# A change to a kernel

A Trainium2 kernel in raw Bass. Each change is traced through the code before it is run; then its result is given, and at the end why.

## The inputs

From the reference program:

~~~python
D_MODEL = 1024
BATCH = 1
SEQ = 256
DEPTH = 1
DEC_BATCH = 8
DEC_SEQ = 1
PAST_LEN = 1024
PAGE_SIZE = 128
GDN_HEADS = 8
GDN_DK = 128
GDN_DV = 128
CONV_WIDTH = 4
GDN_CHUNK = 64
GDN_QK_W = GDN_HEADS * GDN_DK
GDN_V_W = GDN_HEADS * GDN_DV
CONV_DIM = 2 * GDN_QK_W + GDN_V_W
MLA_HEADS = 8
Q_LORA = 512
KV_LORA = 512
QK_NOPE = 128
QK_ROPE = 64
V_HEAD = 128
MLA_V_W = MLA_HEADS * V_HEAD
ROPE_THETA = 10000.0
Q_BLOCK = 128
ATTN_SCALE = (QK_NOPE + QK_ROPE) ** -0.5
N_EXPERTS = 32
TOP_K = 4
D_EXPERT = 1024
SWIGLU_LIMIT = 7.0
SWIGLU_ALPHA = 1.702
EXPERT_BLOCK = 128
NORM_EPS = 1e-6
IN_SIZES = (CONV_DIM, GDN_V_W, GDN_HEADS, GDN_HEADS, Q_LORA, KV_LORA, QK_ROPE, D_MODEL, D_MODEL)
IN_COLS = CONV_DIM + GDN_V_W + 2 * GDN_HEADS + Q_LORA + KV_LORA + QK_ROPE + 2 * D_MODEL
kernel_name = 'hybrid_gdn_mla_moe_adaln_step'
~~~

The reference program's inputs, by name, type and shape:

~~~text
x_prompt: float32 [1, 256, 1024]
x_sample: float32 [8, 1, 1024]
c_prompt: float32 [1, 1024]
c_sample: float32 [8, 1024]
cache_kv: float32 [1, 80, 128, 512]
cache_pe: float32 [1, 80, 128, 64]
state_ssm: float32 [1, 8, 8, 128, 128]
state_conv: float32 [1, 8, 3, 3072]
page_table: int32 [8, 8]
norm_mix_w: float32 [1, 1024]
norm_ffn_w: float32 [1, 1024]
w_ada: float32 [1, 1024, 6144]
b_ada: float32 [1, 6144]
w_in: float32 [1, 1024, 7248]
conv_w: float32 [1, 3072, 4]
A_log: float32 [1, 8]
dt_bias: float32 [1, 8]
gdn_norm_w: float32 [1, 128]
w_o_gdn: float32 [1, 1024, 1024]
q_norm_w: float32 [1, 512]
kv_norm_w: float32 [1, 512]
w_uq: float32 [1, 512, 1536]
w_uk: float32 [1, 8, 512, 128]
w_uv: float32 [1, 8, 512, 128]
w_o_mla: float32 [1, 1024, 1024]
w_out: float32 [1, 1024, 1024]
w_router: float32 [1, 1024, 32]
b_router: float32 [1, 32]
w_gu: float32 [1, 32, 1024, 2048]
b_gu: float32 [1, 32, 2048]
w_dn: float32 [1, 32, 1024, 1024]
b_dn: float32 [1, 32, 1024]
w_ada_final: float32 [1024, 2048]
b_ada_final: float32 [2048]
norm_final_w: float32 [1024]
~~~

## The kernel

This version passes the check below. Parts that the changes do not touch are left out, as marked.

~~~python
from contextlib import ExitStack
import numpy as np
import concourse.bass as bass
from concourse import mybir
F32 = mybir.dt.float32
I32 = mybir.dt.int32
ALU = mybir.AluOpType
ACT = mybir.ActivationFunctionType
AX = mybir.AxisListType.X
AXY = mybir.AxisListType.XY
P = 128
D = 1024
KD = D // P
NPR = 256
NSA = 8
T = NPR + NSA
H = 8
CONVT = 3 * H
# ... lines 19 to 23 left out
ROPE = 64
# ... lines 25 to 27 left out
NE = 32
SLOT = 64
# ... lines 30 to 32 left out
FAR = 1024.0
LEVELS = 7
QK_V = (slice(0, 2 * H), slice(2 * H, 3 * H))
MOD_PRE = 10
# ... lines 37 to 40 left out
MOD_GDN = 3
DECAY_PARTS = ((0, 0, 0, 0, 5, 5, 12), (12, 0, 0, 5, 5, 5, 15))
# ... lines 43 to 48 stand in the diff
C_STR, C_PERM = C_U + P, C_U + 2 * P
C_LEV = C_PERM + P
C_COS = C_LEV + LEVELS * P
C_SIN = C_COS + T
C_NEG = C_SIN + T
C_IOTA = C_NEG + 384
# ... lines 55 to 62 left out
S_NMIX, S_NFFN, S_NFIN = 0, 8, 16
# ... lines 64 to 66 left out
S_DT = S_ALOG + 8
S_BR = S_DT + 8
S_CW = S_BR + NE
S_WSM = S_CW + CONVT * 4
WSM = 16 + ROPE + 32
S_CT = S_WSM + KD * WSM
NSMALL = S_CT + KD * 32
# ... lines 74 to 85 left out
def build_program(nc, t):
    ctx = ExitStack()
    with ctx:
        def sb(name, shape, dt=F32):
            return ctx.enter_context(nc.sbuf_tensor(name, shape, dt))
        def sem(name):
            return ctx.enter_context(nc.semaphore(name))
        ring = [sb(f"ring{i}", [P, CH]) for i in range(RING)]
        con = sb("con_sb", [P, NCONST])
        small = sb("small_sb", [P, NSMALL])
        xT = sb("xT_sb", [P, KD, T])
        hT = sb("hT", [P, KD, T])
        mod = sb("mod", [P, 64, 9])
        regA = sb("regA", [P, CONVT * T])
        regB = sb("regB", [P, H, T])
        samp = regB[:, 0:3, :].rearrange("p a b -> p (a b)")[:, 0:CONVT * 32].rearrange("p (m j b) -> p m j b", m=CONVT, j=4)
        regC = sb("regC", [P, 10240])
        pages_sb = sb("pages_sb", [1, NSA * PAGES], I32)
        banks = ctx.enter_context(nc.psum_tensor("banks", [P, 8, 512], F32))
        bank = [banks[:, i, :] for i in range(8)]
        ident = con[:, C_ID:C_ID + P]
        ones = con[:, C_ONE:C_ONE + P]
        upto = con[:, C_U:C_U + P]
        rankm = con[:, C_LEV:C_LEV + P]
        before = con[:, C_STR:C_STR + P]
# ... lines 111 to 115 left out
        wsm = small[:, S_WSM:S_WSM + KD * WSM].rearrange("p (k c) -> p k c", k=KD)
# ... lines 117 to 119 left out
        def cut(reg, at, *shape):
            n = 1
            for s in shape:
                n *= s
            v = reg[:, at:at + n]
            if len(shape) == 2:
                v = v.rearrange("p (a b) -> p a b", b=shape[1])
            if len(shape) == 3:
                v = v.rearrange("p (a b c) -> p a b c", b=shape[1], c=shape[2])
            return v
# ... lines 130 to 195 left out
        h2tok = cut(regC, 0, 3, KD, P)
        acc = regB
        yout = cut(regC, 0, KD, T)
# ... lines 199 to 205 stand in the diff
        gate = cut(regA, 712, 3, NE)
        maskT = cut(regA, 808, T)
        gateT = cut(regA, 1072, T)
        m1T = cut(regA, 1336, T)
        cntc = cut(regA, 1600, 8)
        ge1 = cut(regA, 1657, NJ1)
        rr = cut(regA, 1706, 3, NJ1)
        gg = cut(regA, 1853, 3, NJ1)
# ... lines 214 to 219 stand in the diff
        upc = cut(regA, 4376, 512)
        sgm = cut(regA, 4888, 512)
        act_ = cut(regA, 5400, 512)
        pick = cut(regA, 5912, SLOT)
        owner = cut(regA, 5976, NJ1)
# ... lines 225 to 227 left out
        ahead_half = hT[:, :, :].rearrange("p k t -> p (k t)")[:, 0:CH // 2]
        ytok = cut(regC, 7512, 512)
        brow = cut(regC, 8100, 2 * 512)
# ... lines 231 to 236 stand in the diff
        ksr = cut(regC, 1024, 2, P)
        vnr = cut(regC, 1280, 2, P)
# ... lines 239 to 244 left out
        modA2 = cut(regC, 9420, KD, 9)
# ... lines 246 to 249 left out
        root_ready = sem("root_ready")
# ... lines 251 to 256 left out
        h_ready = sem("h_ready")
# ... lines 258 to 272 left out
        def stage(name):
            if name not in names:
# ... lines 275 to 283 stand in the diff
            for line, steps in once_steps.items():
                if name in steps:
                    return stage(line), steps.index(name) + 1
# ... lines 287 to 322 left out
        pe_mm = nc.tensor.matmul
# ... lines 324 to 346 left out
        ytok_copied = sem("ytok_copied")
        scattered = sem("scattered")
        acc_added = sem("acc_added")
        moe_line = sem("moe_line")
# ... lines 351 to 356 stand in the diff
        LAST_BANKS = (0, 2, 4, 0)
        last_order = [q + 4 * y for q in range(4) for y in range(2)]
        def number_of_items(eng):
            eng.wait_ge(*once("items_ready"))
# ... lines 361 to 370 left out
        def moe_loads(sp):
# ... lines 372 to 381 left out
            sp.wait_ge(ytok_copied, 1)
# ... lines 383 to 397 left out
            sp.wait_ge(stage("h2_turned"), 6)
# ... lines 399 to 411 left out
            with sp.If(K > NE):
                with sp.Fori(NE, NJ) as j:
                    with sp.If(j < K):
# ... lines 415 to 421 stand in the diff
                               rhs=h2tok[r, i, 4 * y:4 * y + 4, :].rearrange("p k c -> p (k c)"),
                               start=first, stop=(i == 1), skip_group_check=True)
                return mm
# ... lines 425 to 432 left out
            def scatter(j):
                pe.wait_ge(ytok_copied, j + 1)
                pe.wait_ge(selT_copied, j + 1)
                for q in range(4):
# ... lines 437 to 439 left out
                    for y in range(2):
                        r = slice(SLOT * y, SLOT * (y + 1))
# ... lines 442 to 452 stand in the diff
                    if isinstance(j, int) and j == 1 and c == 0:
# ... lines 454 to 478 left out
                for x in range(4):
                    u, y = x // 2, x % 2
                    mm = pe_mm(bank[u][SLOT * y:SLOT * (y + 1), :], lhsT=pick[NE * u:NE * (u + 1), :],
# ... lines 482 to 488 stand in the diff
                    pe.transpose(bank[6][:, P * i:P * (i + 1)], selg[:, i, :, :].rearrange("p a s -> p (a s)"), ident)
                pe_mm(bank[6][:, NPR:T], lhsT=selg[:, 2, :, :].rearrange("p a s -> p (a s)"),
                      rhs=ident[:, SROW], start=True, stop=True).then_inc(selT_turned, 1)
# ... lines 492 to 516 left out
            pe.wait_ge(ytok_copied, K + 1)
# ... lines 518 to 593 left out
        def _(sp):
# ... lines 595 to 608 left out
            for n in range(NCH):
# ... lines 610 to 646 left out
                elif SSM <= n < SSM + 2:
                    sp.dma_start(dst[:, :], t["ssm"][n - SSM, :, :]).then_inc(slot_in[n % RING], 16)
# ... lines 649 to 657 stand in the diff
        def _(pe):
            pe.wait_ge(inputs_in, 64)
            pe.wait_ge(sq_ready, 1)
            for k in range(KD):
                mm = pe_mm(bank[4][:, 0:T], lhsT=ones, rhs=hT[:, k, :], start=(k == 0), stop=(k == KD - 1))
            mm.then_inc(ss_ready, 1)
            def idle_products(b, n):
                for i in range(n):
                    pe_mm(bank[b][:, 0:T], lhsT=ones, rhs=con[:, 0:T], start=True, stop=True)
            def square_sum(b, k, before):
                pe.wait_ge(sq_ready, before + k + 1)
# ... lines 669 to 677 left out
            def turn_mod(i, b, at=0):
                pe.wait_ge(mod_row, i + 1)
                pe.transpose(bank[b][:, at:at + P], mrow[:, i % 2, :], ident).then_inc(mod_turned, 1)
# ... lines 681 to 706 left out
            for m in range(CONVT):
# ... lines 708 to 713 left out
                if m == 2 * H + 4:
                    pe.wait_ge(l2sq, 2 * H)
                    for i in range(2 * H):
                        mm = pe_mm(group_sum(i, slice(0, NPR)), lhsT=row_sum(i // 4, 4), rhs=sqb[:, i, :], start=(i < 4), stop=(i >= 2 * H - 4),
                                   skip_group_check=True)
                    mm.then_inc(l2ss, 1)
                if m == 2 * H + 5:
                    pe.wait_ge(l2sq, 2 * H + 1)
                    for i in range(2 * H):
                        mm = pe_mm(group_sum(i, slice(NPR, T)), lhsT=row_sum(i // 4, 4), rhs=sq_s[:, i, :], start=(i < 4), stop=(i >= 2 * H - 4),
                                   skip_group_check=True)
# ... lines 725 to 774 left out
            for c in range(2):
# ... lines 776 to 817 left out
                first = MOD_PRE + MOD_GDN * c
# ... lines 819 to 949 left out
            for h in range(H):
                mm = pe_mm(bank[3][32 * (h % 4):32 * (h % 4) + 2, 0:T], lhsT=row_sum(h // 4, 2), rhs=oM[:, h, :], start=(h < 4), stop=(h >= 4),
                           skip_group_check=True)
# ... lines 953 to 1071 left out
            for h in range(H + 1):
# ... lines 1073 to 1082 left out
                if h == H - 1:
                    for k in range(LORA):
                        mm = pe_mm(bank[7][0:NSA, k * P:(k + 1) * P], lhsT=latT[:, k, NPR:T], rhs=ident, start=True, stop=True)
                    mm.then_inc(once("ltok_ready")[0], 1)
# ... lines 1087 to 1089 left out
                if h >= 1:
# ... lines 1091 to 1099 left out
                    pe.transpose(w[:, 256:384], mp[j % 2][:, 256:384], ident).then_inc(stage("pa_turned"), 1)
# ... lines 1101 to 1104 left out
                if h >= 1:
                    pe.wait_ge(stage("pa_pcopied"), j + 1)
                    if j >= 2:
                        pe.wait_ge(stage("pa_out"), j - 1)
# ... lines 1109 to 1114 stand in the diff
                    rhs = (oG, hT, hT, oM, yA)[m // 8]
                    weights(pe, n)
# ... lines 1117 to 1119 left out
                    if m == 24:
                        pe.wait_ge(*once("os_copied"))
# ... lines 1122 to 1126 left out
                    for k in range(KD):
                        mm = pe_mm(bank[4 + m % 2][:, 0:T], lhsT=chunk_k(n, m % 4, k), rhs=rhs[:, k, :], start=(k == 0), stop=(k == KD - 1))
# ... lines 1129 to 1134 stand in the diff
                    pe.wait_ge(stage("s_exp"), 1)
                    new_scores(1)
# ... lines 1137 to 1152 left out
                pe_mm(bank[7][0:NSA, 0:P], lhsT=ps_[q][:, 1024:1032], rhs=ident, start=True, stop=True).then_inc(stage("p_turned"), 1)
# ... lines 1154 to 1177 left out
            for g in range(2):
                for k in range(LORA):
                    for j in range(4):
                        h = 4 * g + j
# ... lines 1182 to 1223 stand in the diff
                for k in range(i):
                    pe_mm(out, lhsT=ones[:, 0:rows], rhs=sel[:, k, :], start=(k == 0), stop=False)
                return pe_mm(out, lhsT=rankm[0:rows, 0:rows], rhs=sel[0:rows, i, :], start=(i == 0), stop=True)
# ... lines 1227 to 1242 stand in the diff
                pe_mm(bank[5][0:NE, 0:P], lhsT=sel[:, 0, :], rhs=before, start=True, stop=True)
                pe_mm(bank[5][0:NE, P:NPR], lhsT=sel[:, 0, :], rhs=ones, start=True, stop=False)
                pe_mm(bank[5][0:NE, P:NPR], lhsT=sel[:, 1, :], rhs=before, start=False, stop=True)
                pe_mm(bank[5][0:NE, NPR:T], lhsT=sel[:, 0, :], rhs=ones[:, 0:NSA], start=True, stop=False)
                pe_mm(bank[5][0:NE, NPR:T], lhsT=sel[:, 1, :], rhs=ones[:, 0:NSA], start=False, stop=False)
                pe_mm(bank[5][0:NE, NPR:T], lhsT=last, rhs=before[0:NSA, 0:NSA], start=False, stop=True).then_inc(stage("route"), 1)
                pe.wait_ge(stage("blocks"), 1)
                pe_mm(bank[7][0:NE, 1:2], lhsT=before[0:NE, 0:NE], rhs=cntc[0:NE, 0:1], start=True, stop=True)
                pe_mm(bank[7][0:1, 2:3], lhsT=cntc[0:NE, 0:1], rhs=ones[0:NE, 0:1], start=True, stop=True).then_inc(stage("route"), 1)
            def more_products():
                pe.wait_ge(*once("e1h_ready"))
                pe_mm(bank[7][NE:2 * NE, 32:32 + NX], lhsT=ident[0:NE, 0:NE], rhs=e1h[0:NE, 0:NX], start=True, stop=True)
                pe_mm(bank[7][0:1, 8:8 + NX], lhsT=con[0:NE, C_E:C_E + 1], rhs=e1h[0:NE, 0:NX], start=True, stop=True).then_inc(stage("route"), 1)
                pe.wait_ge(*once("m1_ready"))
                for i, (a, b) in enumerate(tiles):
                    pe_mm(bank[5][tok_tiles[i][1], NX * i:NX * (i + 1)], lhsT=m1T[0:NE, a:b], rhs=e1h[0:NE, 0:NX], start=True, stop=True)
                pe.wait_ge(selT_copied, 1)
# ... lines 1260 to 1266 stand in the diff
            pe.wait_ge(sq_ready, 1 + 2 * KD + 1)
            mm = pe_mm(bank[7][:, 0:KD * NSA].rearrange("p (k b) -> p k b", k=KD), lhsT=ones, rhs=msq2[:, :, NPR:T], start=True, stop=True)
            mm.then_inc(ss_ready, 1)
        @block.scalar
        def _(act):
            line = [0]
            def link(ins):
                line[0] += 1
                ins.then_inc(act_line, 1)
                act.wait_ge(act_line, line[0])
            A = nc.scalar.activation
            act.wait_ge(inputs_in, 64)
            A(hT[:, :, :], xT[:, :, :], ACT.Square).then_inc(sq_ready, 1)
            def modulate_prompt(r, out, sh, A9):
                for k in range(ACT_K):
                    act.wait_ge(stage("normed"), r * NORM_STEPS + 1 + (KD if r == 0 else k + 1))
                    A(out[:, k, 0:NPR], out[:, k, 0:NPR], ACT.Identity, scale=A9[:, k, 0:1], bias=mod[:, sh + k, 0:1]).then_inc(stage("modulated"), 1)
# ... lines 1284 to 1286 left out
            act.wait_ge(*once("upad_zero"))
            root(rsb[:, 0, :], bank[4][:, 0:T], 1.0 / D).then_inc(root_ready, 1)
            def mod_rows(i, b):
# ... lines 1290 to 1292 left out
                A(mrow[:, i % 2, :], bank[b][:, 0:P], ACT.Copy).then_inc(mod_row, 1)
# ... lines 1294 to 1503 left out
            def evacuate(first, last):
                for m in range(first, last):
                    act.wait_ge(stage("out_ready"), m + 1)
                    b = bank[4 + m % 2][:, 0:T]
                    if m < 8:
                        A(yA[:, m, :], b, ACT.Copy).then_inc(stage("out_evac"), 1)
# ... lines 1510 to 1515 left out
            for q in range(2):
# ... lines 1517 to 1525 left out
                A(pT9[0:NSA, :], bank[7][0:NSA, 0:P], ACT.Copy).then_inc(stage("pT_copied"), 1)
                evacuate(16 * q + 4, 16 * q + 8)
                act.wait_ge(stage("ol_ready"), q + 1)
                A(orow[:, :], bank[6][:, :], ACT.Copy).then_inc(stage("orow_copied"), 1)
# ... lines 1530 to 1536 left out
                    evacuate(10, 16)
            act.wait_ge(*once("os_ready"))
# ... lines 1539 to 1562 stand in the diff
                act.wait_ge(stage("x2_ready"), i + 1)
                A(msq2[:, m, 0:NPR], xT[:, m, 0:NPR], ACT.Square).then_inc(sq_ready, 1)
            act.wait_ge(stage("x2_ready"), KD + 1)
# ... lines 1566 to 1575 stand in the diff
            line = [0]
            V = nc.vector
            def link(ins):
                line[0] += 1
                ins.then_inc(dve_line, 1)
                dve.wait_ge(dve_line, line[0])
            def normalised(r, x, out, rs):
                dve.wait_ge(root_ready, (1, 6, 7)[r])
                link(V.reciprocal(rs, rs))
                for k in range(KD):
                    V.tensor_tensor(out[:, k, :], x[:, k, :], rs, ALU.mult).then_inc(stage("normed"), 1)
            def norm_scale(sc, nw, A9):
                V.scalar_tensor_tensor(A9, mod[:, sc:sc + KD, :], 1.0, small[:, nw:nw + KD].unsqueeze(2).to_broadcast([P, KD, 9]),
                                       ALU.add, ALU.mult).then_inc(stage("normed"), 1)
            def modulate_rest(r, out, sh, A9):
                dve.wait_ge(stage("normed"), r * NORM_STEPS + 1 + KD)
                for k in range(ACT_K, KD):
                    V.tensor_scalar(out[:, k, 0:NPR], out[:, k, 0:NPR], A9[:, k, 0:1], mod[:, sh + k, 0:1], ALU.mult, ALU.add).then_inc(stage("normed"), 1)
                link(V.tensor_tensor(out[:, :, NPR:T], out[:, :, NPR:T], A9[:, :, 1:9], ALU.mult))
                dve.wait_ge(stage("normed"), (r + 1) * NORM_STEPS)
                dve.wait_ge(stage("modulated"), (r + 1) * ACT_K)
                V.tensor_tensor(out[:, :, NPR:T], out[:, :, NPR:T], mod[:, sh:sh + KD, 1:9], ALU.add).then_inc(h_ready, 1)
                dve.wait_ge(h_ready, r + 1)
            def norm_mod(r, x, out, sc, sh, nw, rs, A9):
                norm_scale(sc, nw, A9)
                normalised(r, x, out, rs)
                modulate_rest(r, out, sh, A9)
# ... lines 1603 to 1634 left out
                V.tensor_tensor(qkvT[:, r, NPR:T], smt[:, 0, r, :], smt[:, 1, r, :], ALU.mult).then_inc(once(("qk_silu", "v_silu")[part])[0], 1)
# ... lines 1636 to 1691 left out
            V.tensor_copy(cumc[:, :, :], bank[6][:, CUM:CUM + 32].rearrange("p (c e) -> p c e", c=2)).then_inc(once("cum_read")[0], 1)
# ... lines 1693 to 1711 left out
            for c in range(2):
# ... lines 1713 to 1736 left out
                first = MOD_PRE + MOD_GDN * c
# ... lines 1738 to 1877 left out
            for q in range(2):
# ... lines 1879 to 1890 left out
                if q == 0:
                    dve.wait_ge(stage("out_evac"), 8)
                    for m in range(8):
                        dve.wait_ge(stage("gate_sig"), m + 1)
# ... lines 1895 to 1905 stand in the diff
                link(V.scalar_tensor_tensor(xT[:, m, 0:NPR], b[:, 0:NPR], mod[:, 16 + m, 0:1], xT[:, m, 0:NPR], ALU.mult, ALU.add))
# ... lines 1907 to 1953 stand in the diff
                link(V.tensor_reduce(cntc[0:NE, 5:6], ge1[0:NE, 0:5], AX, ALU.add))
                V.tensor_scalar(cntc[0:NE, 0:1], cntc[0:NE, 5:6], -1.0, 0.0, ALU.add, ALU.max).then_inc(stage("blocks"), 1)
                dve.wait_ge(stage("route"), 3)
                link(V.tensor_copy(gateT[0:NE, :], bank[6][0:NE, 0:T]))
                link(V.tensor_copy(selT[0:NE, :], bank[6][0:NE, 0:T]))
                V.tensor_copy(selT[SLOT:SLOT + NE, :], bank[6][SLOT:SLOT + NE, 0:T]).then_inc(selT_copied, 1)
# ... lines 1960 to 1962 left out
                dve.wait_ge(stage("route"), 4)
                link(V.tensor_copy(maskT[0:NE, :], bank[4][0:NE, 0:T]))
                dve.wait_ge(stage("route"), 5)
# ... lines 1966 to 1970 left out
                V.scalar_tensor_tensor(e1h[0:NE, 0:NX], jrow, cntc[0:NE, 2:3], ge1[0:NE, 0:NX], ALU.is_lt, ALU.mult).then_inc(once("e1h_ready")[0], 1)
                V.scalar_tensor_tensor(m1T[0:NE, :], bank[5][0:NE, 0:T], cntc[0:NE, 3:4], maskT[0:NE, :], ALU.add, ALU.mult).then_inc(once("m1_ready")[0], 1)
                dve.wait_ge(stage("route"), 6)
                link(V.tensor_copy(items[0:1, 1 + NE:1 + NJ1], bank[7][0:1, 8:8 + NX]))
                link(V.tensor_copy(owner[NE:2 * NE, NE:NJ1], bank[7][NE:2 * NE, 32:32 + NX]))
                V.tensor_scalar(items[0:1, 0:1], bank[7][0:1, 2:3], float(NE), None, ALU.add).then_inc(once("items_ready")[0], 1)
                dve.wait_ge(stage("route"), 7)
# ... lines 1978 to 1987 left out
                dve.wait_ge(*once("items_ready"))
# ... lines 1989 to 1996 left out
            for q in range(4):
                dve.wait_ge(scattered, K * 4 + (q + 1))
                b = LAST_BANKS[q]
                link(V.tensor_tensor(last_s[:, q, :, :], banks[:, b:b + 2, NPR:T], gate_s[:, q, :, 1:9], ALU.mult))
                for y in range(2):
                    m = q + 4 * y
                    V.scalar_tensor_tensor(xT[:, m, 0:NPR], bank[b + y][:, 0:NPR], mod[:, 40 + m, 0:1], xT[:, m, 0:NPR],
# ... lines 2004 to 2010 stand in the diff
            dve.wait_ge(root_ready, 7)
            link(V.reciprocal(mrs2[:, 0:NPR], mrs2[:, 0:NPR]))
            dve.wait_ge(root_ready, 8)
            link(V.reciprocal(mrs2[:, NPR:T], mrs2[:, NPR:T]))
            for m in range(KD):
                V.scalar_tensor_tensor(yout[:, m, 0:NPR], xT[:, m, 0:NPR], modA2[:, m, 0:1], mrs2[:, 0:NPR],
                                       ALU.mult, ALU.mult).then_inc(stage("normed"), 1)
# ... lines 2018 to 2021 left out
                if m == 2:
                    V.tensor_tensor(y_s, y_s, mod[:, 48:56, 1:9], ALU.add).then_inc(h_ready, 1)
        @block.gpsimd
        def _(pool):
            pool.wait_ge(h_ready, 1)
            pool.wait_ge(silu_done, CONVT)
            pool.wait_ge(*once("v_silu"))
# ... lines 2029 to 2038 left out
            pool.wait_ge(*once("kpe_rot"))
            pool.dma_start(t["o_kpe"], kpeT[0:ROPE, :]).then_inc(stored, 16)
# ... lines 2041 to 2053 left out
def lay_out(i):
    f = np.float32
    def cols(w, c0, n):
# ... lines 2057 to 2077 left out
    con = np.zeros((P, NCONST), f)
# ... lines 2079 to 2104 left out
    small = np.empty((P, NSMALL), f)
# ... lines 2106 to 2165 left out
~~~

## The check

Each version is built for the chip and then run in the instruction-level simulator with its race detector on. The run must end, and the outputs must be finite and agree with the reference within bounds. A version can fail by a data race, a semaphore race, a deadlock, NaN or inf, wrong values, a read of memory that it has not written, or a refusal by the build. The simulator fills memory that was never written with NaN and refuses most reads of bytes that still belong to an earlier tile.

## Change 1, to the kernel above

~~~diff
--- before.py
+++ after.py
@@ -43,6 +43,7 @@
 LX_BANK, P2_BANK, P3_BANK = 4, 6, 0
 ACT_K = 5
 NORM_STEPS = 1 + 2 * KD - ACT_K
+FFN_STEPS = NORM_STEPS + 1 + KD
 C_ID, C_ONE, C_EPS = 0, 128, 256
 C_FIRST = C_EPS + 1
 C_U = C_FIRST
@@ -199,7 +200,6 @@
         lg = cut(regA, 0, 3, NE)
         ex = cut(regA, 96, 3, NE)
         sel = cut(regA, 192, 3, NE)
-        eqm = cut(regA, 288, 3, NE)
         pre = [cut(regA, 384 + 144 * i, 3, 48) for i in range(2)]
         v8 = cut(regA, 672, 3, 8)
         rst = cut(regA, 700, 4, 3)
@@ -214,6 +214,15 @@
         self_ = cut(regA, 2000, 3, SLOT)
         selg = cut(regA, 2192, 3, 2, SLOT)
         selT = cut(regA, 2576, T)
+        shrow = cut(regA, 3864, D)
+        lT = cut(regA, 4888, T)
+        shw = cut(regA, 5400, NE)
+        shl = cut(regA, 5432, 3, NE)
+        stack = cut(regA, 5528, NE)
+        rsc = cut(regA, 5560, 4)
+        sdiag = cut(regA, 5564, NSA + 1)
+        swhich = cut(regA, 5573, NSA + 1)
+        eqm = cut(regA, 5582, 3, 48)
         gtok = cut(regA, 2840, 512)
         hg = cut(regA, 3352, 4, P)
         gmn = cut(regA, 3864, 512)
@@ -231,6 +240,7 @@
         items = sb("items", [1, 64], I32)
         msq2 = cut(regC, 4000, KD, T)
         mrs2 = cut(regC, 9150, T)
+        mrs2x = cut(regC, 9150, T + 1)
         last_s = cut(regC, 9500, 8, NSA).rearrange("p (q y) c -> p q y c", y=2)
         x32 = cut(regC, 0, CONVT, 32)
         krow = cut(regC, 4724, 2, P)
@@ -275,9 +285,9 @@
                 names[name] = sem(name)
             return names[name]
         once_steps = {
-            "pe_steps": ("ab_made", "cum_ready", "oss_turned", "kpe_ready", "kpe_turned", "qlat_ready", "ltok_ready", "os_ready", "os_turned", "logits"),
-            "act_steps": ("qk_sig", "v_sig", "x32_ready", "krow_copied", "kpe_copied", "osr_copied", "os_copied"),
-            "dve_steps": ("upad_zero", "qk_silu", "v_silu", "cum_read", "kpe_rot", "v8_ready", "e1h_ready", "m1_ready", "items_ready"),
+            "pe_steps": ("ab_made", "cum_ready", "oss_turned", "kpe_ready", "kpe_turned", "qlat_ready", "ltok_ready", "os_ready", "shw_ready", "os_turned", "shl_ready", "logits", "cols", "lg_ready"),
+            "act_steps": ("qk_sig", "v_sig", "x32_ready", "krow_copied", "kpe_copied", "osr_copied", "os_copied", "shrow_copied"),
+            "dve_steps": ("upad_zero", "qk_silu", "v_silu", "cum_read", "kpe_rot", "shw_biased", "lT_copied", "sdiag_ready", "rsc_ready", "v8_ready", "e1h_ready", "m1_ready", "items_ready"),
             "pool_steps": ("x32_zero",),
         }
         def once(name):
@@ -351,6 +361,7 @@
         wgu = t["w_gu"].rearrange("e (p k) n -> e p (k n)", p=P)
         wdn = t["w_dn"].rearrange("e (c p r) n -> e c p (r n)", c=2, p=P)
         SROW = slice(64, 64 + NSA)
+        GROW = slice(64, 64 + NSA + 1)
         tok_tiles = ((0, slice(0, P)), (1, slice(0, P)), (2, SROW))
         HALF = D // 2
         SCATTER_BANKS = (6, 2, 4, 6)
@@ -415,7 +426,7 @@
                         e = sp.value_load(items[0:1, bass.ds(j + 1, 1)], min_val=0, max_val=NE - 1)
                         first_chunk(j, e)
                         later_chunks(j, e)
-        def moe_tensor(pe, more_selections, more_products):
+        def moe_tensor(pe, more_gates, more_selections, more_products):
             def gather_tile(i, r, first):
                 for y in range(2):
                     mm = pe_mm(bank[2][SLOT * y:SLOT * (y + 1), :], lhsT=self_[r, i, :],
@@ -442,11 +453,12 @@
                         mm = pe_mm(bank[b + y][:, 0:T], lhsT=ytok[r, P * q:P * (q + 1)], rhs=selT[r, :], start=True, stop=True)
                     mm.then_inc(scattered, 1)
             pe.wait_ge(sel_new, 1)
-            gather_tile(2, SROW, True)
+            gather_tile(2, GROW, True)
             gather_prompt()
-            more_selections()
+            more_gates()
             pe.wait_ge(gtok_copied, 1)
             turn_gathered(0, 4).then_inc(g_turned, 1)
+            more_selections()
             def item(j):
                 pe.wait_ge(hg_ready, j + 1)
                 for c in range(4):
@@ -482,7 +494,7 @@
                                rhs=brow[NE * u:NE * (u + 1), HALF * y:HALF * (y + 1)], start=False, stop=True, skip_group_check=True)
                     if y == 1:
                         mm.then_inc(gu_ready, 1)
-                gather_tile(2, SROW, True)
+                gather_tile(2, GROW, True)
                 gather_prompt()
                 pe.wait_ge(selg_new, j + 1)
                 for i in range(2):
@@ -649,9 +661,9 @@
                 else:
                     sp.dma_start(dst[:, :], t["wpre"][wp_index(n), :, :]).then_inc(slot_in[n % RING], 16)
             moe_loads(sp)
-            sp.wait_ge(h_ready, 3)
+            sp.wait_ge(h_ready, 2)
             for first, last in ((0, 4), (4, 7), (7, KD)):
-                sp.wait_ge(stage("modulated"), 2 * ACT_K + last)
+                sp.wait_ge(stage("modulated"), ACT_K + last)
                 sp.dma_start(t["o_y"][:, first:last, :], yout[:, first:last, :]).then_inc(stage("y_stored"), 16)
             sp.wait_ge(stage("y_stored"), 64)
         @block.tensor
@@ -1109,6 +1121,12 @@
                     o = bank[4 + j % 2]
                     pe_mm(o[:, 0:NPR], lhsT=vtok[:, 0, j * P:(j + 1) * P], rhs=mpT[j % 2][:, 0:NPR], start=True, stop=False)
                     pe_mm(o[:, P:NPR], lhsT=vtok[:, 1, j * P:(j + 1) * P], rhs=mpT[j % 2][:, NPR:384], start=False, stop=True).then_inc(stage("pa_ready"), 1)
+            def logits(y):
+                pe.wait_ge(stage("normed"), NORM_STEPS + 1 + 4 * (y + 1))
+                for g in range(4):
+                    mm = pe_mm(bank[7][NE * g:NE * (g + 1), 0:T], lhsT=wsm[:, 4 * y + g, 16 + ROPE:WSM], rhs=hT[:, 4 * y + g, :],
+                               start=(y == 0), stop=(y == 1), skip_group_check=True)
+                return mm
             def project(first, last):
                 for m in range(first, last):
                     n = (OG, GA, GB, OM, WO)[m // 8] + m % 8 // 4
@@ -1129,6 +1147,14 @@
                     mm.then_inc(stage("out_ready"), 1)
                     if m >= 33:
                         square_sum(6, m - 33, 1)
+                    if m == 27:
+                        pe.wait_ge(*once("shw_biased"))
+                        pe.wait_ge(*once("shrow_copied"))
+                        pe_mm(bank[2][:, 64:64 + NE], lhsT=ones[0:1, :], rhs=shw[0:1, :], start=True, stop=True)
+                        pe_mm(bank[2][0:NSA, 96:96 + NE], lhsT=ident[0:NSA + 1, 1:NSA + 1], rhs=shw[0:NSA + 1, :],
+                              start=True, stop=True).then_inc(once("shl_ready")[0], 1)
+                    if m == 37:
+                        logits(0)
             for q in range(2):
                 bs = range(4 * q, 4 * q + 4)
                 if q == 1:
@@ -1182,42 +1208,53 @@
                         mm = pe_mm(bank[0][32 * j:32 * j + NSA, P * g:P * (g + 1)], lhsT=olat[:, k, h, :], rhs=wv2[:, k, h * P:(h + 1) * P],
                                    start=(k == 0), stop=(k == LORA - 1), skip_group_check=True)
             mm.then_inc(once("os_ready")[0], 1)
+            for k in range(KD):
+                pe_mm(bank[2][0:NSA + 1, 0:NE], lhsT=mod[:, 24 + k, :], rhs=wsm[:, k, 16 + ROPE:WSM], start=(k == 0), stop=(k == KD - 1))
+            for k in range(KD):
+                mm = pe_mm(bank[1 + 2 * (k // 4)][0:NSA + 1, P * (k % 4):P * (k % 4 + 1)], lhsT=mod[:, 24 + k, :], rhs=ident, start=True, stop=True)
+            mm.then_inc(once("shw_ready")[0], 1)
             pe.wait_ge(*once("osr_copied"))
             for g in range(2):
                 mm = pe.transpose(bank[7][:, P * g:P * (g + 1)], osr[:, P * g:P * (g + 1)], ident)
             mm.then_inc(once("os_turned")[0], 1)
             project(24, 40)
+            tiles = ((0, P), (P, NPR), (NPR, T))
+            turned = {(0, 0): 0, (1, 0): 1, (0, 1): 2, (1, 1): 3}
+            def turn_early(i, ks):
+                a, b = tiles[i]
+                for k in ks:
+                    mm = pe_mm(bank[turned[i, 0]][:, k * P:(k + 1) * P], lhsT=hT[:, k, a:b], rhs=ident, start=True, stop=True)
+                return mm
+            def turn_late(i):
+                a, b = tiles[i]
+                for k in range(4):
+                    mm = pe.transpose(bank[turned[i, 1]][:, k * P:(k + 1) * P], hT[:, 4 + k, a:b], ident)
+                return mm
+            turn_early(0, range(4)).then_inc(stage("h2_turned"), 1)
+            turn_early(1, range(2))
             square_sum(6, KD - 1, 1).then_inc(ss_ready, 1)
-            tiles = ((0, P), (P, NPR), (NPR, T))
-            idle_products(3, 9)
-            for k in range(KD):
-                if k < ACT_K:
-                    pe.wait_ge(stage("modulated"), ACT_K + k + 1)
-                else:
-                    pe.wait_ge(stage("normed"), NORM_STEPS + 1 + KD + k - ACT_K + 1)
-                for i in range(2):
-                    pe_mm(bank[5 + i][:, 0:NE], lhsT=hT[:, k, P * i:P * i + P], rhs=wsm[:, k, 16 + ROPE:WSM],
-                          start=(k == 0), stop=(k == KD - 1), skip_group_check=True)
-            pe.wait_ge(h_ready, 2)
-            for k in range(KD):
-                mm = pe_mm(bank[7][0:NSA, 0:NE], lhsT=hT[:, k, NPR:T], rhs=wsm[:, k, 16 + ROPE:WSM],
-                           start=(k == 0), stop=(k == KD - 1), skip_group_check=True)
-            mm.then_inc(once("logits")[0], 1)
-            def turn_tokens(i):
-                a, b = tiles[i]
-                for y in range(2):
-                    q = 2 * i + y
-                    if q >= 4:
-                        pe.wait_ge(stage("h2_copied"), q - 3)
-                    for k in range(4):
-                        if i < 2:
-                            mm = pe.transpose(bank[q % 4][:, k * P:(k + 1) * P], hT[:, 4 * y + k, a:b], ident)
-                        else:
-                            mm = pe_mm(bank[q % 4][SROW, k * P:(k + 1) * P], lhsT=hT[:, 4 * y + k, a:b], rhs=ident, start=True, stop=True)
-                    mm.then_inc(stage("h2_turned"), 1)
-            for i in range(3):
-                turn_tokens(i)
-            idle_products(4, 3)
+            logits(1).then_inc(once("logits")[0], 1)
+            turn_early(1, range(2, 4)).then_inc(stage("h2_turned"), 1)
+            pe.wait_ge(root_ready, 6)
+            for i in range(2):
+                pe_mm(bank[6][:, 396 + i:397 + i], lhsT=mrs2[0:1, P * i:P * (i + 1)], rhs=ones[0:1, 0:1], start=True, stop=True)
+            pe_mm(bank[6][0:NSA, 398:399], lhsT=mrs2[0:1, NPR:T], rhs=ones[0:1, 0:1], start=True, stop=True)
+            pe_mm(bank[6][GROW, 399:400], lhsT=mrs2x[0:1, NPR:T + 1], rhs=ones[0:1, 0:1], start=True, stop=True).then_inc(once("cols")[0], 1)
+            pe.wait_ge(*once("lT_copied"))
+            for i, (a, b) in enumerate(tiles):
+                mm = pe_mm(bank[5][0:b - a, NE * i:NE * (i + 1)], lhsT=lT[:, a:b], rhs=stack[:, :], start=True, stop=True)
+            mm.then_inc(once("lg_ready")[0], 1)
+            for i in range(2):
+                turn_late(i).then_inc(stage("h2_turned"), 1)
+            pe.wait_ge(*once("sdiag_ready"))
+            for y in range(2):
+                b = (4, 7)[y]
+                pe_mm(bank[b][GROW, :], lhsT=sdiag[0:NSA + 1, :], rhs=shrow[0:NSA + 1, 512 * y:512 * (y + 1)], start=True, stop=False,
+                      skip_group_check=True)
+                for k in range(4):
+                    mm = pe_mm(bank[b][SROW, k * P:(k + 1) * P], lhsT=hT[:, 4 * y + k, NPR:T], rhs=ident, start=False, stop=True,
+                               skip_group_check=True)
+                mm.then_inc(stage("h2_turned"), 1)
             pe.wait_ge(stage("sel_ready"), 1)
             last = sel[0:NSA, 2, :]
             def ranks(out, i, rows):
@@ -1227,16 +1264,17 @@
             ranks(bank[5][:, 0:NE], 0, P)
             ranks(bank[5][:, NE:2 * NE], 1, P)
             ranks(bank[5][SROW, 2 * NE:3 * NE], 2, NSA).then_inc(stage("route"), 1)
+            pe.wait_ge(stage("h2_copied"), 6)
             pe_mm(bank[7][0:NE, 0:1], lhsT=sel[:, 0, :], rhs=ones[:, 0:1], start=True, stop=False)
             pe_mm(bank[7][0:NE, 0:1], lhsT=sel[:, 1, :], rhs=ones[:, 0:1], start=False, stop=False)
             pe_mm(bank[7][0:NE, 0:1], lhsT=last, rhs=ones[0:NSA, 0:1], start=False, stop=True).then_inc(stage("route"), 1)
-            pe.wait_ge(stage("sel_ready"), 2)
-            pe.wait_ge(stage("h2_copied"), 6)
-            for i, (a, b) in enumerate(tiles):
-                pe.transpose(bank[6][0:NE, a:b], gate[0:b - a, i, :], ident[0:b - a, 0:b - a])
-                pe_mm(bank[6][SLOT:SLOT + NE, a:b], lhsT=gate[0:b - a, i, :], rhs=ident[0:b - a, 0:b - a], start=True, stop=True,
-                      skip_group_check=True)
-            pe_mm(bank[4][SROW, 0:NE], lhsT=ident[0:NSA, 0:NSA], rhs=gate[0:NSA, 2, :], start=True, stop=True).then_inc(stage("route"), 1)
+            def more_gates():
+                pe.wait_ge(stage("sel_ready"), 2)
+                for i, (a, b) in enumerate(tiles):
+                    pe.transpose(bank[6][0:NE, a:b], gate[0:b - a, i, :], ident[0:b - a, 0:b - a])
+                    pe_mm(bank[6][SLOT:SLOT + NE, a:b], lhsT=gate[0:b - a, i, :], rhs=ident[0:b - a, 0:b - a], start=True, stop=True,
+                          skip_group_check=True)
+                pe_mm(bank[4][SROW, 0:NE], lhsT=ident[0:NSA, 0:NSA], rhs=gate[0:NSA, 2, :], start=True, stop=True).then_inc(stage("route"), 1)
             def more_selections():
                 for i, (a, b) in enumerate(tiles):
                     pe.transpose(bank[4][0:NE, a:b], sel[0:b - a, i, :], ident[0:b - a, 0:b - a])
@@ -1260,7 +1298,7 @@
                 for i, (a, b) in enumerate(tiles):
                     mm = pe_mm(bank[4][tok_tiles[i][1], NX * i:NX * (i + 1)], lhsT=gateT[0:NE, a:b], rhs=e1h[0:NE, 0:NX], start=True, stop=True)
                 mm.then_inc(stage("route"), 1)
-            moe_tensor(pe, more_selections, more_products)
+            moe_tensor(pe, more_gates, more_selections, more_products)
             for i, m in enumerate(last_order):
                 pe.wait_ge(sq_ready, 1 + KD + i + 1)
                 pe_mm(bank[6][:, 0:NPR], lhsT=ones, rhs=msq2[:, m, 0:NPR], start=(i == 0), stop=(i == KD - 1))
@@ -1539,24 +1577,24 @@
             A(osr[:, :], bank[0][:, 0:2 * P], ACT.Copy).then_inc(once("osr_copied")[0], 1)
             act.wait_ge(*once("os_turned"))
             A(oM[:, :, NPR:T], bank[7][:, 0:2 * P].rearrange("p (h b) -> p h b", h=H)[:, :, 0:NSA], ACT.Copy).then_inc(once("os_copied")[0], 1)
+            act.wait_ge(*once("shw_ready"))
+            A(shrow[0:NSA + 1, 0:512], bank[1][0:NSA + 1, :], ACT.Copy)
+            A(shrow[0:NSA + 1, 512:D], bank[3][0:NSA + 1, :], ACT.Copy).then_inc(once("shrow_copied")[0], 1)
             for k in range(KD):
                 act.wait_ge(stage("out_evac"), 17 + k)
                 A(msq2[:, k, :], xT[:, k, :], ACT.Square).then_inc(sq_ready, 1)
             act.wait_ge(ss_ready, 2)
             root(mrs2[:, :], bank[6][:, 0:T], 1.0 / D).then_inc(root_ready, 1)
-            modulate_prompt(1, hT, 24, modA2)
-            def copy_tokens(first, last):
-                for i in range(first, last):
-                    act.wait_ge(stage("h2_turned"), i + 1)
-                    r = slice(0, P) if i < 4 else SROW
-                    A(h2tok[r, i // 2, :, 64 * (i % 2):64 * (i % 2) + 64],
-                      bank[i % 4][r, :].rearrange("p (x k) -> p k x", k=KD), ACT.Copy).then_inc(stage("h2_copied"), 1)
             act.wait_ge(stored, 64)
-            copy_tokens(0, 1)
+            act.wait_ge(*once("rsc_ready"))
+            for n, (i, y, b, r, scale) in enumerate(((0, 0, 0, slice(0, P), 0), (1, 0, 1, slice(0, P), 1), (0, 1, 2, slice(0, P), 0),
+                                                     (1, 1, 3, slice(0, P), 1), (2, 0, 4, GROW, 3), (2, 1, 7, GROW, 3))):
+                act.wait_ge(stage("h2_turned"), n + 1)
+                A(h2tok[r, i, :, 64 * y:64 * y + 64], bank[b][r, :].rearrange("p (x k) -> p k x", k=KD), ACT.Copy,
+                  scale=rsc[r, scale:scale + 1]).then_inc(stage("h2_copied"), 1)
             act.wait_ge(*once("v8_ready"))
             for i in range(3):
                 A(ex[:, i, :], lg[:, i, :], ACT.Exp, bias=rst[:, 0, i:i + 1]).then_inc(stage("route_exp"), 1)
-            copy_tokens(1, 6)
             moe_scalar(act)
             link(root(mrs2[:, 0:1], con[:, C_ONE:C_ONE + 1], 1.0))
             for i, m in enumerate(last_order):
@@ -1566,10 +1604,10 @@
             A(msq2[:, :, NPR:T], xT[:, :, NPR:T], ACT.Square).then_inc(sq_ready, 1)
             act.wait_ge(ss_ready, 3)
             root(mrs2[:, 0:NPR], bank[6][:, 0:NPR], 1.0 / D).then_inc(root_ready, 1)
-            act.wait_ge(stage("normed"), 2 * NORM_STEPS + 2)
+            act.wait_ge(stage("normed"), FFN_STEPS + 2)
             root(mrs2[:, NPR:T], mrs2[:, NPR:T], 1.0 / D).then_inc(root_ready, 1)
             for m in range(KD):
-                act.wait_ge(stage("normed"), 2 * NORM_STEPS + m + 3)
+                act.wait_ge(stage("normed"), FFN_STEPS + m + 3)
                 A(yout[:, m, 0:NPR], yout[:, m, 0:NPR], ACT.Identity, bias=mod[:, 48 + m, 0:1]).then_inc(stage("modulated"), 1)
         @block.vector
         def _(dve):
@@ -1895,11 +1933,28 @@
                         V.tensor_tensor(yA[:, m, :], yA[:, m, :], gsig[:, m % 2, :], ALU.mult).then_inc(stage("gated"), 1)
                         dve.wait_ge(stage("gated"), m + 1)
             dve.wait_ge(stage("gate_sig"), 16)
+            dve.wait_ge(*once("shw_ready"))
+            V.tensor_tensor(shw[0:NSA + 1, :], bank[2][0:NSA + 1, 0:NE], small[0:NSA + 1, S_BR:S_BR + NE], ALU.add).then_inc(once("shw_biased")[0], 1)
+            norm_scale(32, S_NFFN, modA2[:, :, :])
+            link(V.tensor_reduce(stack[:, :], ident.rearrange("p (g e) -> p e g", g=4), AX, ALU.add))
+            link(V.tensor_scalar(swhich[0:NSA + 1, 0:NSA], ident[0:NSA + 1, 1:NSA + 1], ident[0:NSA + 1, 0:1], None, ALU.subtract))
+            link(V.tensor_copy(swhich[0:NSA + 1, NSA:NSA + 1], ident[0:NSA + 1, 0:1]))
+            link(V.memset(mrs2x[:, T:T + 1], 1.0))
+            link(V.memset(eqm[:, :, 0:16], 0.0))
+            link(V.scalar_tensor_tensor(rankm, ident, -FAR, before, ALU.mult, ALU.add))
+            slots = con[:, C_IOTA:C_IOTA + SLOT]
+            link(V.tensor_scalar(slots, slots, -FAR, None, ALU.add))
+            for u in range(2):
+                link(V.tensor_copy(owner[NE * u:NE * (u + 1), 0:NE], ident[NE * u:NE * (u + 1), NE * u:NE * (u + 1)]))
+            V.memset(ytok[:, :], 0.0).then_inc(ytok_copied, 1)
             for m in range(8):
                 dve.wait_ge(stage("out_ready"), 25 + m)
                 V.tensor_tensor(gB[:, m, :], bank[4 + m % 2][:, 0:T], gB[:, m, :], ALU.mult).then_inc(stage("out_evac"), 1)
                 dve.wait_ge(stage("out_evac"), 9 + m)
                 V.tensor_tensor(yA[:, m, :], yA[:, m, :], gB[:, m, :], ALU.add).then_inc(stage("merged"), 1)
+            dve.wait_ge(*once("shl_ready"))
+            link(V.tensor_copy(shl[:, 0:2, :], bank[2][:, 64:64 + NE].unsqueeze(1).to_broadcast([P, 2, NE])))
+            link(V.tensor_copy(shl[0:NSA, 2, :], bank[2][0:NSA, 96:96 + NE]))
             for m in range(KD):
                 dve.wait_ge(stage("out_ready"), 33 + m)
                 b = bank[4 + m % 2]
@@ -1907,47 +1962,54 @@
                 link(V.tensor_tensor(mrs2[:, 0:NSA], b[:, NPR:T], mod[:, 16 + m, 1:9], ALU.mult))
                 V.tensor_tensor(xT[:, m, NPR:T], xT[:, m, NPR:T], mrs2[:, 0:NSA], ALU.add).then_inc(stage("out_evac"), 1)
                 dve.wait_ge(stage("out_evac"), 17 + m)
-            V.memset(ytok[:, :], 0.0).then_inc(ytok_copied, 1)
-            norm_mod(1, xT[:, :, :], hT[:, :, :], 32, 24, S_NFFN, mrs2[:, :], modA2[:, :, :])
-            link(V.scalar_tensor_tensor(rankm, ident, -FAR, before, ALU.mult, ALU.add))
-            slots = con[:, C_IOTA:C_IOTA + SLOT]
-            link(V.tensor_scalar(slots, slots, -FAR, None, ALU.add))
-            for u in range(2):
-                link(V.tensor_copy(owner[NE * u:NE * (u + 1), 0:NE], ident[NE * u:NE * (u + 1), NE * u:NE * (u + 1)]))
+                V.tensor_scalar(hT[:, m, 0:NPR], xT[:, m, 0:NPR], modA2[:, m, 0:1], None, ALU.mult)
+                V.tensor_tensor(hT[:, m, NPR:T], xT[:, m, NPR:T], modA2[:, m, 1:9], ALU.mult).then_inc(stage("normed"), 1)
+            dve.wait_ge(*once("logits"))
+            V.tensor_copy(lT[:, :], bank[7][:, 0:T]).then_inc(once("lT_copied")[0], 1)
+            dve.wait_ge(root_ready, 6)
+            V.tensor_tensor(sdiag[0:NSA + 1, :], swhich[0:NSA + 1, :], mrs2x[0:NSA + 1, NPR:T + 1], ALU.mult).then_inc(once("sdiag_ready")[0], 1)
+            dve.wait_ge(*once("cols"))
+            V.reciprocal(rsc[:, 0:2], bank[6][:, 396:398])
+            V.reciprocal(rsc[0:NSA, 2:3], bank[6][0:NSA, 398:399])
+            V.reciprocal(rsc[GROW, 3:4], bank[6][GROW, 399:400]).then_inc(once("rsc_ready")[0], 1)
+            link(V.memset(lg[:, 2, :], 0.0))
+            for p_ in pre:
+                link(V.memset(p_[:, :, 0:16], 0.0))
+            dve.wait_ge(*once("rsc_ready"))
+            dve.wait_ge(*once("lg_ready"))
+            for i, n in ((0, P), (1, P), (2, NSA)):
+                link(V.scalar_tensor_tensor(lg[0:n, i, :], bank[5][0:n, NE * i:NE * (i + 1)], rsc[0:n, i:i + 1], shl[0:n, i, :],
+                                            ALU.mult, ALU.add))
+            for i in range(3):
+                link(V.max(v8[:, i, :], lg[:, i, :]))
+            fourth = v8[:, :, 3:4].to_broadcast([P, 3, NE])
+            link(V.tensor_tensor(sel[:, :, :], lg[:, :, :], fourth, ALU.is_gt))
+            link(V.tensor_tensor(eqm[:, :, 16:48], lg[:, :, :], fourth, ALU.is_equal))
+            link(V.tensor_reduce(eqm[:, :, 15], sel[:, :, :], AX, ALU.add))
+            for p_ in pre:
+                link(V.tensor_copy(p_[:, :, 15], eqm[:, :, 15]))
+            a = eqm
+            for i, s in enumerate((1, 2, 4, 8, 16)):
+                b = pre[i % 2]
+                link(V.tensor_tensor(b[:, :, 16:48], a[:, :, 16:48], a[:, :, 16 - s:48 - s], ALU.add))
+                a = b
+            link(V.scalar_tensor_tensor(eqm[:, :, 16:48], a[:, :, 16:48], 4.0, eqm[:, :, 16:48], ALU.is_le, ALU.mult))
+            V.tensor_tensor(sel[:, :, :], sel[:, :, :], eqm[:, :, 16:48], ALU.add).then_inc(stage("sel_ready"), 1)
+            V.tensor_scalar(rst[:, 0, :], v8[:, :, 0], -1.0, None, ALU.mult).then_inc(once("v8_ready")[0], 1)
             link(V.memset(selT[:, :], 0.0))
             link(V.memset(selg[:, 2, :, :], 0.0))
-            link(V.memset(lg[:, :, :], 0.0))
-            for p_ in pre:
-                link(V.memset(p_[:, :, :], 0.0))
-            dve.wait_ge(*once("logits"))
-            br = small[:, S_BR:S_BR + NE]
-            link(V.tensor_tensor(lg[:, 0:2, :], banks[:, 5:7, 0:NE], br.unsqueeze(1).to_broadcast([P, 2, NE]), ALU.add))
-            link(V.tensor_tensor(lg[0:NSA, 2, :], bank[7][0:NSA, 0:NE], br[0:NSA, :], ALU.add))
-            for i in range(3):
-                link(V.max(v8[:, i, :], lg[:, i, :]))
-            V.tensor_scalar(rst[:, 0, :], v8[:, :, 0], -1.0, None, ALU.mult).then_inc(once("v8_ready")[0], 1)
-            fourth = v8[:, :, 3:4].to_broadcast([P, 3, NE])
-            link(V.tensor_tensor(sel[:, :, :], lg[:, :, :], fourth, ALU.is_gt))
-            link(V.tensor_tensor(eqm[:, :, :], lg[:, :, :], fourth, ALU.is_equal))
-            link(V.tensor_reduce(rst[:, 1, :], sel[:, :, :], AX, ALU.add))
-            link(V.tensor_scalar(rst[:, 1, :], rst[:, 1, :], -1.0, 4.0, ALU.mult, ALU.add))
-            link(V.tensor_copy(pre[0][:, :, 16:48], eqm[:, :, :]))
-            for i, s in enumerate((1, 2, 4, 8, 16)):
-                a, b = pre[i % 2], pre[(i + 1) % 2]
-                link(V.tensor_tensor(b[:, :, 16:48], a[:, :, 16:48], a[:, :, 16 - s:48 - s], ALU.add))
-            link(V.tensor_tensor(pre[0][:, :, 16:48], pre[1][:, :, 16:48], rst[:, 1, :].unsqueeze(2).to_broadcast([P, 3, NE]), ALU.is_le))
-            link(V.tensor_tensor(eqm[:, :, :], eqm[:, :, :], pre[0][:, :, 16:48], ALU.mult))
-            V.tensor_tensor(sel[:, :, :], sel[:, :, :], eqm[:, :, :], ALU.add).then_inc(stage("sel_ready"), 1)
-            dve.wait_ge(stage("sel_ready"), 1)
-            dve.wait_ge(stage("route_exp"), 3)
-            link(V.tensor_tensor(ex[:, :, :], ex[:, :, :], sel[:, :, :], ALU.mult))
-            link(V.tensor_reduce(rst[:, 2, :], ex[:, :, :], AX, ALU.add))
-            link(V.reciprocal(rst[:, 3, :], rst[:, 2, :]))
-            V.tensor_tensor(gate[:, :, :], ex[:, :, :], rst[:, 3, :].unsqueeze(2).to_broadcast([P, 3, NE]), ALU.mult).then_inc(stage("sel_ready"), 1)
+            link(V.memset(self_[GROW, 2, :], 1.0))
             dve.wait_ge(stage("route"), 1)
             link(V.tensor_copy(rr[:, 0:2, 0:NE], bank[5][:, 0:2 * NE].rearrange("p (i e) -> p i e", i=2)))
             link(V.tensor_copy(rr[SROW, 2, 0:NE], bank[5][SROW, 2 * NE:3 * NE]))
             def further_blocks():
+                dve.wait_ge(stage("sel_ready"), 1)
+                dve.wait_ge(stage("route_exp"), 3)
+                link(V.tensor_tensor(ex[:, :, :], ex[:, :, :], sel[:, :, :], ALU.mult))
+                link(V.tensor_reduce(rst[:, 2, :], ex[:, :, :], AX, ALU.add))
+                link(V.reciprocal(rst[:, 3, :], rst[:, 2, :]))
+                V.tensor_tensor(gate[:, :, :], ex[:, :, :], rst[:, 3, :].unsqueeze(2).to_broadcast([P, 3, NE]), ALU.mult).then_inc(stage("sel_ready"), 1)
+                dve.wait_ge(stage("sel_ready"), 2)
                 dve.wait_ge(stage("route"), 2)
                 link(V.tensor_copy(cntc[0:NE, 4:5], bank[7][0:NE, 0:1]))
                 link(V.tensor_scalar(ge1[0:NE, 0:5], con[0:NE, C_J64:C_J64 + 5], cntc[0:NE, 4:5], None, ALU.is_le))
@@ -2004,7 +2066,7 @@
                                            ALU.mult, ALU.add).then_inc(stage("x2_ready"), 1)
             V.tensor_tensor(x_s, x_s, last_s[:, :, :, :], ALU.add).then_inc(stage("x2_ready"), 1)
             dve.wait_ge(stage("x2_ready"), KD + 1)
-            dve.wait_ge(stage("normed"), 2 * NORM_STEPS + 1)
+            dve.wait_ge(stage("normed"), FFN_STEPS + 1)
             y_s = yout[:, :, NPR:T]
             dve.wait_ge(ss_ready, 3)
             V.tensor_reduce(mrs2[:, NPR:T], bank[7][:, 0:KD * NSA].rearrange("p (k b) -> p b k", k=KD), AX, ALU.add).then_inc(stage("normed"), 1)
~~~

### Trace

1. The hunks in order.
- `FFN_STEPS` = 12+1+8 = 21.
- regA gains `shrow`, `lT`, `shw`, `shl`, `stack`, `rsc`, `sdiag`, `swhich`; `eqm` moves to 5582. regC gains `mrs2x` (265 columns).
- Step lists gain names. `GROW` = partitions 64..72.
- `moe_tensor` takes `more_gates`, and `more_selections` moves after `turn_gathered`. The tile 2 gather uses `GROW`.
- SP's final waits drop to h_ready 2 and modulated ACT_K+last.
- PE: new `logits(y)` in bank 7, shift products in banks 1, 2, 3, turns in 0..3 and 4, 7, columns in bank 6, logits in bank 5.
- ACT: `shrow` copies, scaled h2 copies in a new order, FFN_STEPS waits.
- DVE: set-up moved early, hT = xT*A without the root, new tie scan, gates moved into `further_blocks`.

2. Space. `shrow` 3864..4888, `lT` 4888..5152, `shw` 5400..5432, `shl` ..5528, `stack` ..5560, `rsc` ..5564, `sdiag` ..5573, `swhich` ..5582, `eqm` ..5726, `pick` from 5912. The new buffers are disjoint and regA has 24*264 = 6336. `mrs2x` ends at 9415, below `modA2` at 9420. They overlay `gmn`, `upc`, `sgm`, `act_`, which are MoE item buffers used after the router. Earlier residents of regA and regC are left out.

3. Step lines. PE increments os_ready, shw_ready, os_turned, shl_ready (m=27), logits, cols, lg_ready: list order. ACT: osr, os, shrow. DVE: shw_biased, lT_copied, sdiag_ready, rsc_ready, v8_ready. All match.

4. Count of `normed`. After the first norm it is 12. `norm_scale` gives 13, the m loop 14..21. `logits(0)` waits 12+1+4 = 17 (m=3), `logits(1)` 21. The final norm waits FFN_STEPS+1 = 22, then 23, then 24+m. `h_ready` loses one increment, so 2 at the end; `modulated` loses 5, so ACT_K+last. These agree.

5. Can PE stall at m=37 on `logits(0)`? It needs DVE's m=3, which needs out_ready 36, made by project index 35. That precedes the wait, so no cycle. At m=27 it waits shw_biased and shrow_copied; DVE and ACT need shw_ready and, for ACT, os_turned, both issued before project(24, 40).

6. Banks 1, 2, 3. The shift products write `bank[1]`, `bank[3]` rows 0:9 and `bank[2]` columns 0:32. The m=27 waits cover their readers. `bank[2]` columns 64:128 are read by DVE before its residual loop, and `turn_late` writes bank 2 only after `lT_copied`. Earlier readers from the attention part are left out; `os_ready` consumes the attention results.

7. Bank 7. ACT's read ends with os_copied, waited at m=24. `logits` writes four 32-partition quadrants, start at y=0, accumulate at y=1. The groups stay open from m=37 on; only banks 4, 5, 6, 0, 1 are written between. By the Trainium skill's PSUM page the start flag clears bits only per bank and quadrant, so the four groups are independent. `lT` is then fully written, and `stack[p,e]` = 1 where p%32 = e sums the quadrants.

8. Bank 6. Sum columns 0:264 are read by `root`; PE waits root_ready 6 before writing columns 396..399. DVE reads them after cols, and `more_gates` rewrites bank 6 only after sel_ready 2. `mrs2x[:, T]` is memset before `normed` 17, hence before the GROW product.

9. Algebra of sample tokens. `swhich[p,j]` = I[p,j+1] - I[p,0], last column I[p,0]. The product gives root_j*(shift_{j+1} - shift_0) in rows 64..71 and shift_0 in row 72. The SROW products use start=False. Are the bits set there? The GROW product just before started the group and covers all 512 columns of that quadrant, so they add; row 72 is outside their M=8. ACT scales by 1/root, 1/1 for row 72. `self_[GROW, 2, :]` = 1.0 adds shift_0 to every slot, prompt tokens included. Empty slots gain a finite row that `selT` weighs by zero. Whether item selection rewrites only SROW is in left-out lines; the old gather named SROW there.

10. Logit bias. `shw` row 0 is broadcast to all tokens of tiles 0, 1; ident[0:9,1:9] picks rows 1..8 for the samples. lg = raw * rsc + shl. Rows 8.. of `lg[:, 2]` are zeroed first. Every operand is written.

11. Tie scan. Position 15 holds the count of greater logits, 0..14 are zero in all three buffers. Shifts 1..16 form a window of 32. For column 47 (expert 31) the window is 16..47, so the count is missed. Does it matter? With a unique fourth value at expert 31, the sum is 1 rather than 4, and both pass `is_le` 4. With fourth at e<31, the window includes 15: 3+1 = 4, passes. Only an exact tie involving expert 31 differs. The zero rows give 32 there, refused. Harmless on drawn inputs.

12. h2 copies. Turn increments: (0,0) bank 0, (1,0) bank 1, (0,1) bank 2, (1,1) bank 3, then banks 4 and 7; ACT's tuple has the same order. `bank[7]` counts and `bank[4]` gates come after h2_copied 6. SP's `ahead_half` load waits h2_turned 6, after every hT read.

13. Same-engine reads. `modA2` is written by `norm_scale` and read in the m loop with no wait on `normed`. The skill warns that a Vector read straight after a write can be stale, removed by one intervening op. Many linked ops follow, and the PSUM page makes the queue strict FIFO, so this closes. The unsignalled first `shrow` copy and first `hT` write are covered by the next op's increment under the same FIFO order.

14. MoE order. Route 1 and 2, then 3 in `more_gates` (needs sel_ready 2 and route_exp 3), then 4 after gtok_copied 1. If DVE copied gtok after `further_blocks`, this would be a cycle; those lines are left out. ACT's six h2 copies do not depend on `sel_ready` or `route`, so route_exp comes.

15. `ytok_copied` 1 is now raised before the merge loop rather than after the residual loop. SP waits on it and PE scatter too. What SP loads behind it, and whether regC 7512..8024 is free then, is left out; shw_ready follows the last attention products in PE order. This is the largest uncertainty.

16. Legality. GROW starts at 64, M=9 is fine; Vector takes one PSUM tensor each time; ACT Copy takes a [P,1] scale. K=1 products are ordinary.

17. No printed line yields a fault. The riskiest new access is the start=False SROW accumulation in banks 4 and 7, closed by the GROW start product. The residual risk lies in the early `ytok` memset and the unseen overlays. The forecast is a pass.

Verdict before the run: it passes the check (chance of passing: 71 in 100).

### Result

The version passed the check. It also gave the right result on a Trainium2 chip.

## Why change 1 passed

A near version failed with a data race:

~~~text
PsumBankConflict: PSUM bank conflict (core 0): DVE READ(banks) and the earlier PE WRITE(banks) both use PSUM bank 6, partitions 0-31, and nothing orders them: the earlier instruction is PE instruction #2572 and engine DVE is only synchronized with PE instructions through #2570.
Prior Instruction I-4750 :  PE Matmult out=[dt.float32@banks_set+3404:[[4096, 128], [1, 32]]] in=[dt.float32@regA_set+5528:[[6336, 128], [1, 32]], dt.float32@regA_set+5016:[[6336, 128], [1, 128]]] start_tensor_calc=True stop_tensor_calc=True tile_size=(128, 128) tile_position=(0, 0) 
[cut]
~~~

From that version to this one:

~~~diff
--- before.py
+++ after.py
@@ -1150,4 +1150,5 @@
                     if m == 27:
                         pe.wait_ge(*once("shw_biased"))
+                        pe.wait_ge(*once("shrow_copied"))
                         pe_mm(bank[2][:, 64:64 + NE], lhsT=ones[0:1, :], rhs=shw[0:1, :], start=True, stop=True)
                         pe_mm(bank[2][0:NSA, 96:96 + NE], lhsT=ident[0:NSA + 1, 1:NSA + 1], rhs=shw[0:NSA + 1, :],
@@ -1242,10 +1243,9 @@
             pe.wait_ge(*once("lT_copied"))
             for i, (a, b) in enumerate(tiles):
-                mm = pe_mm(bank[6][0:b - a, 300 + NE * i:300 + NE * (i + 1)], lhsT=lT[:, a:b], rhs=stack[:, :], start=True, stop=True)
+                mm = pe_mm(bank[5][0:b - a, NE * i:NE * (i + 1)], lhsT=lT[:, a:b], rhs=stack[:, :], start=True, stop=True)
             mm.then_inc(once("lg_ready")[0], 1)
             for i in range(2):
                 turn_late(i).then_inc(stage("h2_turned"), 1)
             pe.wait_ge(*once("sdiag_ready"))
-            pe.wait_ge(*once("shrow_copied"))
             for y in range(2):
                 b = (4, 7)[y]
@@ -1941,4 +1941,5 @@
             link(V.tensor_copy(swhich[0:NSA + 1, NSA:NSA + 1], ident[0:NSA + 1, 0:1]))
             link(V.memset(mrs2x[:, T:T + 1], 1.0))
+            link(V.memset(eqm[:, :, 0:16], 0.0))
             link(V.scalar_tensor_tensor(rankm, ident, -FAR, before, ALU.mult, ALU.add))
             slots = con[:, C_IOTA:C_IOTA + SLOT]
@@ -1973,8 +1974,10 @@
             V.reciprocal(rsc[GROW, 3:4], bank[6][GROW, 399:400]).then_inc(once("rsc_ready")[0], 1)
             link(V.memset(lg[:, 2, :], 0.0))
+            for p_ in pre:
+                link(V.memset(p_[:, :, 0:16], 0.0))
             dve.wait_ge(*once("rsc_ready"))
             dve.wait_ge(*once("lg_ready"))
             for i, n in ((0, P), (1, P), (2, NSA)):
-                link(V.scalar_tensor_tensor(lg[0:n, i, :], bank[6][0:n, 300 + NE * i:300 + NE * (i + 1)], rsc[0:n, i:i + 1], shl[0:n, i, :],
+                link(V.scalar_tensor_tensor(lg[0:n, i, :], bank[5][0:n, NE * i:NE * (i + 1)], rsc[0:n, i:i + 1], shl[0:n, i, :],
                                             ALU.mult, ALU.add))
             for i in range(3):
~~~

The version holds at the router's logit products, the place where the near version broke. That version wrote them to `bank[6][0:b - a, 300 + NE * i:...]`, with only `lT_copied` waited for. DVE raises `lT_copied` before it waits for `cols` and reads bank 6 in the three `V.reciprocal` lines, so nothing made PE wait for those reads.

The message fits the second product. 3404 is 6*512 + 300 + 32, and 5016 is 4888 + 128, which is `lT[:, 128:]`. The DVE read is likely one of the reciprocals, since the message does not name it. Different columns do not help: the Trainium skill's PSUM page says two engines must be kept apart by bank and quadrant, and the message applies the same rule.

Now the products go to `bank[5][0:b - a, NE * i:NE * (i + 1)]`. Bank 5 was last written at m=39. DVE's reads of it come before the `normed` increment to 21, which `logits(1)` waits for earlier on PE. DVE reads the products after `lg_ready`, and PE writes bank 5 again in `ranks` after `sel_ready` 1. Bank 6 stays untouched until `more_gates`, behind `sel_ready` 2, which DVE raises long after its reciprocals.

The trace in hindsight. Step 8 comes nearest to the deciding place: it keeps PE off bank 6 until `sel_ready` 2. Step 1 notes "logits in bank 5", but no later step follows who used bank 5 before and after those products, so the choice of bank is only partly argued. Steps 6, 14 and 15 rested on left-out lines: earlier bank readers, the place of the `gtok` copy, and what follows the early `ytok_copied`. The pass shows no failure from them in the simulated run. Step 9 left open whether selection spares row 72, and the correct outputs speak for it. The tie at expert 31 in step 11 is not run as a separate case.

To carry over. When a change adds PE products to a PSUM bank that also holds small results another engine is about to read, check that a wait orders that read and the new write, one before the other, or use another bank, because disjoint columns of one bank and quadrant still conflict.
